# A change to a kernel

A Trainium2 kernel in Tile for eight cores. Each change is traced through the code before it is run; then its result is given, and at the end why.

## The inputs

From the reference program:

~~~python
D_MODEL = 1024
BATCH = 1
SEQ = 512
DEPTH = 2
GRID_W = 64
CTX_LEN = 256
HEAD_DIM = 64
NA_HEADS = 8
NA_WIDTH = NA_HEADS * HEAD_DIM
WIN_R = 8
WIN_C = 16
GQA_Q_HEADS = 8
GQA_KV_HEADS = 2
GQA_GROUP = GQA_Q_HEADS // GQA_KV_HEADS
GQA_WIDTH = GQA_Q_HEADS * HEAD_DIM
GQA_KV_WIDTH = GQA_KV_HEADS * HEAD_DIM
Q_BLOCK = 128
ROPE_THETA = 10000.0
ROT_AXIS = HEAD_DIM // 2
EPS = 1e-6
SPLIT_SIZES = (NA_WIDTH, NA_WIDTH, GQA_KV_WIDTH, GQA_KV_WIDTH,
               NA_WIDTH, GQA_WIDTH, NA_WIDTH, GQA_WIDTH, D_MODEL, D_MODEL)
KV_COLS = 2 * NA_WIDTH + 2 * GQA_KV_WIDTH
IN_COLS = sum(SPLIT_SIZES)
kernel_name = "hybrid_na_gqa_prefix_dit"
_drawn_inputs = setup_float32
def setup_float32(seed: int = 0) -> dict:
    key = jax.random.key(0)
    ks = jax.random.split(key, 16)
    f32 = jnp.float32
    nrm = lambda k, shape, s: jax.random.normal(k, shape, f32) * s
    return {
        "x": nrm(ks[0], (BATCH, SEQ, D_MODEL), 1.0),
        "c": nrm(ks[1], (BATCH, D_MODEL), 1.0),
        "ctx": nrm(ks[2], (BATCH, CTX_LEN, D_MODEL), 1.0),
        "c_ctx": nrm(ks[3], (D_MODEL,), 1.0),
        "w_ada": nrm(ks[4], (DEPTH, D_MODEL, 3 * D_MODEL), D_MODEL ** -0.5),
        "b_ada": nrm(ks[5], (DEPTH, 3 * D_MODEL), 0.02),
        "norm_g": 1.0 + nrm(ks[6], (DEPTH, D_MODEL), 0.05),
        "w_in": nrm(ks[7], (DEPTH, D_MODEL, IN_COLS), D_MODEL ** -0.5),
        "q_norm_a": 1.0 + nrm(ks[8], (DEPTH, HEAD_DIM), 0.05),
        "k_norm_a": 1.0 + nrm(ks[9], (DEPTH, HEAD_DIM), 0.05),
        "q_norm_b": 1.0 + nrm(ks[10], (DEPTH, HEAD_DIM), 0.05),
        "k_norm_b": 1.0 + nrm(ks[11], (DEPTH, HEAD_DIM), 0.05),
        "rpb": nrm(ks[12], (DEPTH, NA_HEADS, 2 * WIN_R - 1, 2 * WIN_C - 1), 0.1),
        "w_o_a": nrm(ks[13], (DEPTH, NA_WIDTH, D_MODEL), NA_WIDTH ** -0.5),
        "w_o_b": nrm(ks[14], (DEPTH, GQA_WIDTH, D_MODEL), GQA_WIDTH ** -0.5),
        "w_out": nrm(ks[15], (DEPTH, D_MODEL, D_MODEL), D_MODEL ** -0.5),
    }
def setup_float32(seed=0):
    import zlib
    import numpy as np
    out = dict(_drawn_inputs(seed))
    spreads = {}
    factors = {'b_ada': 3.645,
     'norm_g': 3.98,
     'q_norm_a': 8.0,
     'k_norm_a': 8.0,
     'q_norm_b': 8.0,
     'k_norm_b': 8.0,
     'rpb': 8.0}
    for name, (base, spread) in spreads.items():
        noise = np.random.default_rng([zlib.crc32(name.encode()), seed]).standard_normal(out[name].shape)
        drawn = base * np.exp(spread * noise) if base else spread * noise
        out[name] = __import__('jax').numpy.asarray(drawn.astype(out[name].dtype))
    for name, factor in factors.items():
        out[name] = (out[name] * factor).astype(out[name].dtype)
    return out
def setup_inputs():
    return {k: jnp.asarray(v).astype(jnp.bfloat16) for k, v in setup_float32(0).items()}
~~~

## The kernel

This version passes the check below.

~~~python
import numpy as np
import ml_dtypes
import concourse.tile as tile
import concourse.bass as bass
from concourse.libnrt import PhysicalAddress
from concourse.replica_groups import get_dma_mask_from_physical, logical_to_physical_core_id
from concourse import mybir
AF = mybir.ActivationFunctionType
OP = mybir.AluOpType
AX = mybir.AxisListType
BF, F32, F32R, F16 = mybir.dt.bfloat16, mybir.dt.float32, mybir.dt.float32r, mybir.dt.float16
ALL = ("core_a", "core_b", "hbm")
G = [list(range(8))]
SL = [(0, 3), (1, 5), (3, 7), (5, 8)]
XL = [(0, 4), (0, 6), (2, 8), (4, 8)]
XO = [0, 4, 10, 16]
NEG = -1e30
LO, HI, FULL = slice(0, 64), slice(64, 128), slice(0, 128)
def input_shard_spec():
    return {
        "ctx": (None, ALL, None),
        "w_ada": (None, None, ALL),
        "b_ada": (None, ALL),
        "rpb": (None, ALL, None, None),
    }
def _tables():
    cst = np.zeros((128, 512), np.float32)
    cst[:, 0:128] = np.eye(128)
    cst[:, 128:256] = 1.0 / 1024
    cst[0:64, 256:320] = 1.0 / 64
    cst[64:128, 320:384] = 1.0 / 64
    cst[0:64, 384:448] = np.eye(64)
    for h in range(2):
        for a in range(2):
            for j in range(16):
                cst[64 + a * 32 + h * 16 + j, 384 + 64 + h * 32 + a * 16 + j] = 1.0
    cst = cst.astype(ml_dtypes.bfloat16)
    inv = 1.0 / (10000.0 ** (np.arange(16, dtype=np.float32) / 16))
    rope = np.ones((64, 2, 72), np.float32)
    for a, sl in enumerate((slice(0, 8), slice(8, 72))):
        ang = np.arange(sl.stop - sl.start, dtype=np.float32)[None] * inv[:, None].astype(np.float32)
        for h in range(2):
            s = slice(h * 32 + a * 16, h * 32 + a * 16 + 16)
            rope[s, 0, sl] = np.cos(ang)
            rope[s, 1, sl] = np.sin(ang) if h == 0 else -np.sin(ang)
    p = np.arange(128)
    kc0 = (p // 64) * 8 + p % 8
    mask = np.full((128, 20, 8), NEG, np.float32)
    for kt in range(4):
        for s in range(*XL[kt]):
            qc = s * 8 + np.arange(8)
            cs = np.clip(qc - 8, 0, 48)
            kc = 16 * kt + kc0
            ok = (kc[:, None] >= cs[None]) & (kc[:, None] < cs[None] + 16)
            mask[:, XO[kt] + s - XL[kt][0], :] = np.where(ok, 0.0, NEG)
    late = np.zeros((128, 704), ml_dtypes.bfloat16)
    late[:, 0:256] = cst[:, 256:512]
    late[:, 256:416] = mask.reshape(128, 160).astype(ml_dtypes.bfloat16)
    late[64:128, 416:704] = rope.reshape(64, 144).view(ml_dtypes.bfloat16)
    return np.ascontiguousarray(cst[:, 0:256]), late.view(np.float32)
def kernel(tc, ins, outs):
    nc = tc.nc
    v, sc, gp, pe = nc.vector, nc.scalar, nc.gpsimd, nc.tensor
    out = outs[0]
    x, c, ctx, c_ctx = ins["x"], ins["c"], ins["ctx"], ins["c_ctx"]
    w_ada, b_ada, norm_g, w_in = ins["w_ada"], ins["b_ada"], ins["norm_g"], ins["w_in"]
    pid = nc.partition_id()
    cst_np, late_np = _tables()
    cst_d = nc.inline_tensor(cst_np, name="cst_d")
    late_d = nc.inline_tensor(late_np, name="late_d")
    zero_d = nc.inline_tensor(np.zeros((3, 47), ml_dtypes.bfloat16), name="zero_d")
    rscr = nc.dram_tensor("rscr", (1, 3 * 512), BF, kind="Internal")
    escr = nc.dram_tensor("escr", (2, 16, 15, 32), BF, kind="Internal")
    with tc.sbuf_pool(name="sb", bufs=1) as sb, tc.psum_pool(name="ps", bufs=1) as psp, \
            tc.manual_schedule():
        sc.preload_act_table_set("natural_log_exp_and_others")
        PS = psp.tile([128, 4096], F32, name="PS")
        def B(i):
            return PS[:, 512 * i:512 * i + 512]
        def T(shape, dt, name):
            return sb.tile(shape, dt, name=name)
        cv2 = T([128, 2, 8], BF, "cv2")
        wada = T([128, 2, 8, 384], BF, "wada")
        wsrc = w_ada.rearrange("l (p k) c -> l p k c", p=128)
        cst = T([128, 256], BF, "cst")
        latef = T([128, 352], F32, "late")
        late = latef[:].bitcast(BF)
        rows = T([32, 128], BF, "rows")
        rows2 = T([4, 128], BF, "rows2")
        xn_ = T([128, 1024], BF, "xn")
        xn = xn_[0:64]
        cn_ = T([128, 1024], BF, "cn")
        cn = cn_[0:32]
        nc.sync.dma_start(out=cv2[:, 0, :], in_=c[0, :].rearrange("(p k) -> p k", p=128))
        nc.scalar.dma_start(out=cv2[:, 1, :], in_=c_ctx[:].rearrange("(p k) -> p k", p=128))
        nc.sync.dma_start(out=wada[:, 0, 0:4], in_=wsrc[0, :, 0:4])
        nc.sync.dma_start(out=wada[:, 0, 4:8], in_=wsrc[0, :, 4:8])
        warm_ = T([128, 512], F16, "pt0")
        v.memset(rows[:], 0.0)
        v.memset(warm_[:], 0.0)
        gp.dma_start(out=rows[16:22, :], in_=b_ada[:, :].flatten().rearrange("(r p) -> r p", p=128))
        gp.dma_start(out=rows[0:16, :], in_=norm_g[:, :].flatten().rearrange("(r p) -> r p", p=128))
        gp.dma_start(out=bass.AP(rscr, 0, [[512, 3], [1, 47]]), in_=zero_d[:, :])
        gp.dma_start(out=bass.AP(rscr, 47, [[512, 2], [1, 465]]), in_=ins["rpb"][:, 0].rearrange("l a b -> l (a b)"))
        for r0, nm in ((0, "q_norm_"), (2, "k_norm_")):
            for i in range(2):
                gp.dma_start(out=rows2[r0:r0 + 2, 64 * i:64 * i + 64], in_=ins[nm + "ab"[i]][:, :])
        nc.scalar.dma_start(out=cst[:], in_=cst_d[:, :])
        nc.sync.dma_start(out=xn, in_=x[0].rearrange("(r c) d -> r c d", c=64)[:, bass.ds(pid * 8, 8), :])
        WC = {n: T([128, 8, w], BF, "WC" + n) for n, w in (("k", 128), ("q", 128), ("v", 128), ("z", 128), ("g", 256))}
        WF = {n: T([128, 8, w], F32R, "WF" + n) for n, w in (("k", 128), ("q", 128), ("v", 128), ("z", 128), ("g", 256))}
        WO = T([128, 8, 1024], BF, "WO")
        WOUT = T([128, 8, 1024], BF, "WOUT")
        COLS = {"k": [(0, 1, 64), (1024, 4, 64)], "q": [(1280, 1, 64), (1792, 1, 64)],
                "v": [(512, 1, 64), (1152, 4, 64)], "z": [(2304, 1, 64), (2816, 1, 64)],
                "g": [(3328, 1, 128), (4352, 1, 128)]}
        def load_win(l, names, part=(0, 1)):
            for nm in names:
                for i, (base, div, n) in enumerate(COLS[nm]):
                    if i not in part:
                        continue
                    off = (pid // div if div > 1 else pid) * n + base
                    nc.sync.dma_start(out=WC[nm][:, :, i * n:i * n + n],
                                      in_=w_in[l, :, bass.ds(off, n)].rearrange("(k p) c -> p k c", p=128))
        def conv(nm, e):
            if nm in "kq":
                e.tensor_copy(WF[nm][:, :, 0:64], WC[nm][:, :, 0:64])
                for h in range(2):
                    e.tensor_copy(WF[nm][:, :, 64 + 32 * h:96 + 32 * h].rearrange("p k (a j) -> p k a j", a=2),
                                  WC[nm][:, :, 64:128].rearrange("p k (a h j) -> p k h a j", a=2, h=2)[:, :, h])
            else:
                e.tensor_copy(WF[nm][:], WC[nm][:])
        def load_wo(l):
            for i in range(2):
                hs = slice(4 * i, 4 * i + 4)
                nc.sync.dma_start(out=WO[0:64, hs], in_=ins["w_o_a"][l].rearrange("(h p) c -> p h c", p=64)[:, hs])
                nc.sync.dma_start(out=WO[64:128, hs], in_=ins["w_o_b"][l].rearrange("(h p) c -> p h c", p=64)[:, hs])
        def load_wout(l):
            for i in range(4):
                hs = slice(2 * i, 2 * i + 2)
                nc.sync.dma_start(out=WOUT[:, hs], in_=ins["w_out"][l].rearrange("(k p) c -> p k c", p=128)[:, hs])
        nc.sync.dma_start(out=cn, in_=ctx[0])
        load_win(0, "kq")
        mask = late[:, 256:416].rearrange("p (s c) -> p s c", c=8)
        TB = [T([128, 8, 32], BF, f"TB{l}") for l in range(2)]
        def load_escr(l):
            nc.sync.dma_start(out=escr[l], in_=bass.AP(rscr, 39 + 512 * l, [[1, 16], [31, 15], [1, 32]]))
        def load_tb(l):
            for g2 in range(2):
                nc.sync.dma_start(out=TB[l][g2 * 64:g2 * 64 + 64].rearrange("p a b -> p (a b)"),
                                  in_=bass.AP(escr, (l * 16 + g2 * 8) * 480, [[32, 8], [480, 8], [1, 256]]))
        cf = T([128, 128], F32R, "cf")
        eps = T([128, 1], F32, "eps")
        vec = T([128, 32], F32, "vec")
        qkv = T([128, 4], F32, "qkv")
        rope = latef[:, 208:352].rearrange("p (f n) -> p f n", f=2)
        rg = T([128, 2, 2, 8], F32, "rg")
        XT = T([128, 8, 96], F32, "XT")
        XG = T([128, 8, 96], F32, "XG")
        c35 = T([128, 1], F32, "c35")
        QA, KA, QB, KB = (T([128, 768], F32R, n) for n in ("QA", "KA", "QB", "KB"))
        VA = T([128, 6, 128], F16, "VA")
        VB = T([128, 6, 128], F16, "VB")
        BIAS = T([128, 20, 8, 8], BF, "BIAS")
        MOD = [T([128, 8, 6], F32, f"MOD{l}") for l in range(2)]
        HF = [T([128, 8 * n, 8], F32R, f"HF{n}") for n in (64, 32)]
        AT = [T([128, 8, 96], F16, f"AT{l}") for l in range(2)]
        TG = [T([128, 8, 2, 96], F16, f"TG{l}") for l in range(2)]
        OUT_ = T([128, 8, 512], BF, "OUT")
        XR = xn_[:].bitcast(F32).rearrange("p (s f) -> p s f", s=8)
        xres = cn_[:].bitcast(F32)
        wfree = wada[:].rearrange("p a b c -> p (a b c)").bitcast(F32)
        gR = wfree[:, 0:512]
        gcol = wada[:].rearrange("p a b c -> p (a b c)")[:, 1024:2048].rearrange("p (i b m) -> p i b m", i=2, b=8)
        hv = [HF[q][:].rearrange("p (R t) b -> p R t b", R=8) for q in range(2)]
        ident, on1024, bd64 = cst[:, 0:128], cst[:, 128:256], cf[:]
        zt = T([128, 768], F32, "zt")
        rt = T([128, 2, 2, 512], F32, "rt")
        sq = T([128, 8, 96], BF, "sq")
        rs = T([128, 96], F32, "rs")
        ht = zt[:].rearrange("p (b t) -> p b t", b=8)
        hf = [T([128, n, 8], F32R, f"hf{n}") for n in (64, 32)]
        sqk = [T([128, 512], F32R, f"sqk{i}") for i in range(2)]
        rq = [T([128, 512], F32, f"rq{i}") for i in range(2)]
        pt = [warm_] + [T([128, 512], F16, f"pt{i}") for i in range(1, 6)]
        mm_ = T([128, 4], F32, "mm_")
        ma, mb, mc = (T([128, 4], BF, n) for n in ("ma", "mb", "mc"))
        mbc = T([128, 4], BF, "mbc")
        vt = T([128, 768], F16, "vt")
        sz = T([128, 768], F32, "sz")
        lnd = T([128, 768], F32, "lnd")
        t2 = [lnd[:, 0:512], zt[:, 0:512]]
        att = T([128, 768], F16, "att")
        tg = [T([128, 8, 2, n], F16, f"tg{n}") for n in (64, 32)]
        sg = [T([128, 512], F32, f"sg{i}") for i in range(2)]
        t1 = [t[:] for t in sg]
        m1 = [T([128, 4, 96], F16, f"m1{i}") for i in range(2)]
        m2 = [T([128, 4, 96], F16, f"m2{i}") for i in range(2)]
        mg = T([128, 8, 96], F16, "mg")
        xf = T([128, 8, 64], BF, "xf")
        xo = sq[:].rearrange("p b t -> p (b t)")[:, 0:512]
        v.memset(sz[:], 0.0)
        v.memset(lnd[:], 1.0)
        for e, t, q in ((v, QA, HI), (v, QB, LO), (gp, KA, HI), (gp, KB, LO)):
            e.tensor_copy(t[q, :], sz[q, :])
        gp.memset(BIAS[:], NEG)
        cs_ = T([128, 2, 8], F32, "cs_")
        ce = T([128, 2, 8], F32, "ce")
        chl = T([128, 4, 8], F16, "chl")
        v.memset(eps[:], 1e-6)
        v.memset(c35[:], 35.0)
        v.tensor_scalar(cs_[:], cv2[:], -1.0, 80.0, op0=OP.mult, op1=OP.min)
        sc.activation(ce[:], cs_[:], AF.Exp)
        sc.activation(KA[64:65, :], lnd[64:65, :], AF.Copy)
        sc.activation(KB[0:1, :], lnd[0:1, :], AF.Copy)
        v.tensor_scalar(ce[:], ce[:], 1.0, None, op0=OP.add)
        v.reciprocal(ce[:], ce[:])
        v.tensor_tensor(out=cs_[:], in0=cv2[:], in1=ce[:], op=OP.mult)
        v.tensor_copy(chl[:, 0:2], cs_[:])
        v.tensor_tensor(out=chl[:, 2:4], in0=cs_[:], in1=chl[:, 0:2], op=OP.subtract)
        def warm(n, lhsT, rhs, b=3):
            w = B(b)
            for i in range(n):
                pe.matmul(w[:, 0:rhs.free_size()], lhsT=lhsT, rhs=rhs, start=True, stop=True)
        v.memset(VA[:], 1.0)
        v.memset(VB[:], 1.0)
        warm(11, warm_[:, 0:128], warm_[:])
        shared = [t[:] for t in MOD + HF + AT + TG + [OUT_]] + [XR]
        with tc.collective(replica_groups=G, shared_outs=shared, sems=20) as cc:
            sems = iter(cc.sems)
            def bcast(dst, src, **kw):
                s = next(sems)
                inc = cc.remote_dma_broadcast_einops(dst, src, remote_sem=s, **kw)
                cc.wait_inc(s, inc, acquire=[dst])
            mods = {}
            def mod_part(l):
                mp = B(0 if l else 1)[:, 0:12].rearrange("p (b q) -> p b q", b=3)
                for b in range(3):
                    for k in range(8):
                        pe.matmul(mp[:, b], lhsT=wada[:, l, k, b * 128:b * 128 + 128], rhs=chl[:, :, k],
                                  start=(k == 0), stop=(k == 7))
                mm = T([128, 3, 4], F32, f"mm{l}")
                my = T([128, 3, 2], F32, f"my{l}")
                v.tensor_copy(mm[:], mp)
                v.tensor_tensor(out=my[:], in0=mm[:, :, 0:2], in1=mm[:, :, 2:4], op=OP.add)
                v.tensor_tensor(out=my[:], in0=my[:], in1=vec[:, 16 + 3 * l:19 + 3 * l].unsqueeze(2).to_broadcast([128, 3, 2]), op=OP.add)
                mods[f"my{l}"] = my
                bcast(MOD[l][:], my[:].rearrange("p a b -> p (a b)"), repeat="R p f -> S p R f")
            def mod_use(l):
                md = MOD[l][:].rearrange("p r (b q) -> p (r b) q", q=2)
                gs = T([128, 8, 2], F32, f"gs{l}")
                v.scalar_tensor_tensor(gs[:], md[:, 8:16], 1.0, vec[:, 8 * l:8 * l + 8].unsqueeze(2).to_broadcast([128, 8, 2]), op0=OP.add, op1=OP.mult)
                gth = T([128, 8, 2], F32, f"gth{l}")
                v.tensor_scalar(gth[:], md[:, 16:24], 0.5, None, op0=OP.mult)
                mods[l] = (md[:, 0:8], gs, gth)
            vps = B(4)
            pe.matmul(vps[:, 0:32], lhsT=rows[:], rhs=ident[0:32, 0:32], start=True, stop=True)
            v.tensor_copy(vec[:], vps[:, 0:32])
            mod_part(0)
            load_escr(0)
            load_win(0, "v", (0,))
            qb_ = T([128, 4], BF, "qb_")
            xps = PS[:, 2048:3072].rearrange("p (b t) -> p b t", b=8)
            for b in range(8):
                pe.matmul(xps[:, b, 0:64], lhsT=xn[:, b * 128:b * 128 + 128], rhs=ident[0:64, 0:64], start=True, stop=True)
            for b in range(8):
                pe.matmul(xps[:, b, 64:96], lhsT=cn[:, b * 128:b * 128 + 128], rhs=ident[0:32, 0:32], start=True, stop=True)
            for a, b in ((slice(0, 4), slice(4, 8)), (slice(4, 8), slice(0, 4))):
                sc.activation(sq[:, a], xps[:, a, 0:96], AF.Square)
                v.tensor_copy(XT[:, b], xps[:, b, 0:96])
            v.tensor_copy(WC["v"][0:1, 0, 64:65], mods["my0"][0:1, 0, 0:1])
            load_win(0, "v", (1,))
            nc.sync.dma_start(out=latef[:], in_=late_d[:, :])
            load_win(0, "z")
            load_tb(0)
            def make_qkv():
                v.tensor_copy(cf[:], late[:, 0:128])
                pr = B(6)
                pe.matmul(pr[:, 0:4], lhsT=rows2[:], rhs=ident[0:4, 0:4], start=True, stop=True)
                v.tensor_copy(qb_[:], pr[:, 0:4])
                pr2 = B(7)
                pe.matmul(pr2[:, 0:4], lhsT=late[:, 128:256], rhs=qb_[:], start=True, stop=True)
                v.tensor_scalar(qkv[:, 0:2], pr2[:, 0:2], 0.125, None, op0=OP.mult)
                v.tensor_copy(qkv[:, 2:4], pr2[:, 2:4])
            def scale_x(l, bs, q, e=v):
                s, n = (slice(64, 96), 32) if q else (slice(0, 64), 64)
                gs = mods[l][1]
                e.tensor_tensor(out=XG[:, bs, s], in0=XT[:, bs, s], in1=gs[:, bs, q:q + 1].to_broadcast([128, bs.stop - bs.start, n]), op=OP.mult)
            def norm_h(l):
                ms = B(1)
                for k in range(8):
                    pe.matmul(ms[:, 0:96], lhsT=on1024, rhs=sq[:, k], start=(k == 0), stop=(k == 7))
                sc.activation(rs[:], ms[:, 0:96], AF.Ln, bias=eps[:])
                sc.activation(rs[:], rs[:], AF.Exp, scale=-0.5)
                bc = lambda t, q, n: t[:, :, q:q + 1].to_broadcast([128, 8, n])
                if l == 0:
                    mod_use(0)
                    scale_x(0, slice(0, 8), 1)
                    xg0 = lambda: scale_x(0, slice(0, 8), 0)
                sh = mods[l][0]
                ctx_part = [(1, 0, slice(64, 96))]
                x_parts = [(0, 0, slice(0, 32)), (0, 32, slice(32, 64))]
                for q, t0, s in x_parts + ctx_part if l else ctx_part + x_parts:
                    if l == 0 and s.start == 0:
                        xg0()
                    d = hf[q][:, t0:t0 + 32].rearrange("p t b -> p b t")
                    v.tensor_tensor(out=ht[:, :, s], in0=XG[:, :, s], in1=rs[:, s].unsqueeze(1).to_broadcast([128, 8, 32]), op=OP.mult)
                    v.tensor_tensor(out=d, in0=ht[:, :, s], in1=bc(sh, q, 32), op=OP.add)
                def bcast_ctx():
                    bcast(hv[1].rearrange("p R t b -> p R (t b)"), hf[1][:].rearrange("p t b -> p (t b)"), repeat="R p f -> S p R f")
                if l == 0:
                    bcast_ctx()
                    conv("q", gp)
                for i in range(2):
                    ts = slice(32 * i, 32 * i + 32)
                    bcast(hv[0][:, :, ts].rearrange("p R t b -> p R (t b)"), hf[0][:, ts].rearrange("p t b -> p (t b)"), repeat="R p f -> S p R f")
                if l:
                    bcast_ctx()
                if l == 0:
                    warm(19, on1024, sq[:].rearrange("p b t -> p (b t)")[:, 0:512])
                    return
                wz = sq[:].rearrange("p b t -> p (b t)")[:, 0:512]
                warm(7, on1024, wz)
                xr = XR.rearrange("p s (b c) -> p s b c", b=8)
                xhl = t1[1].bitcast(BF).rearrange("p (i b s c) -> p i s b c", i=2, b=8, s=8)
                xhl_ = t1[1].bitcast(BF).rearrange("p (i b m) -> p i b m", i=2, b=8)
                v.tensor_copy(xhl[:, 0], xr)
                v.tensor_tensor(out=xhl[:, 1], in0=xr, in1=xhl[:, 0], op=OP.subtract)
                for dst, bank, src in ((gR, B(2), gcol), (xres, B(0), xhl_)):
                    if src is not gcol:
                        warm(3, on1024, wz)
                    for b in range(4):
                        for i in range(2):
                            for j in range(2):
                                pe.matmul(bank[64 * j:64 * j + 64, 128 * b:128 * b + 128], lhsT=src[:, i, 4 * j + b], rhs=ident, start=(i == 0), stop=(i == 1))
                    sc.activation(dst, bank, AF.Copy)
                warm(1, on1024, wz)
            def bias_tables(l):
                for kt in range(4):
                    s0, s1 = SL[kt]
                    o = XO[kt] + s0 - XL[kt][0]
                    n = s1 - s0
                    hi = 32 - (s0 - (2 * kt - 1)) * 8
                    src = TB[l][:, ::-1, hi - 8 * n:hi][:, :, ::-1].rearrange("p r (s c) -> p s r c", c=8)
                    gp.tensor_tensor(out=BIAS[:, o:o + n], in0=src,
                                     in1=mask[:, o:o + n].unsqueeze(2).to_broadcast([128, n, 8, 8]), op=OP.add)
            for l in range(2):
                cq = l == 0
                xc = lambda t: t[:, 0:512].rearrange("p (R t) -> p R t", R=8)
                if l == 0:
                    conv("k", gp)
                    norm_h(0)
                    conv("v", gp)
                    conv("z", gp)
                    bias_tables(0)
                    make_qkv()
                    sc.activation(WC["g"][0:1, 0, 0:1], HF[1][0:1, 0, 0:1].bitcast(F32), AF.Copy)
                    load_win(0, "g")
                    nc.sync.dma_start(out=wada[:, 1], in_=wsrc[1])
                    load_wo(0)
                    load_win(1, "kqvz")
                    load_wout(0)
                    load_escr(1)
                    load_tb(1)
                for j, gi in ((0, 2 + l), (1, l)):
                    v.tensor_scalar(rg[HI, j], rope[HI, :, 0:8], qkv[HI, gi:gi + 1], None, op0=OP.mult)
                    for a in range(2):
                        for i in range(2):
                            rr = rg[HI, j, a, 4 * i:4 * i + 4].unsqueeze(1).unsqueeze(3).to_broadcast([64, 8, 4, 8])
                            cc_ = rope[HI, a, 8:72].rearrange("p (s c) -> p s c", s=8).unsqueeze(2).to_broadcast([64, 8, 4, 8])
                            v.tensor_tensor(out=rt[HI, a, j, 256 * i:256 * i + 256].rearrange("p (s r c) -> p s r c", s=8, r=4),
                                            in0=rr, in1=cc_, op=OP.mult)
                def px(dst, nm, rhs, off=0):
                    for k in range(8):
                        pe.matmul(dst, lhsT=WF[nm][:, k, off:off + 128], rhs=rhs(k), start=(k == 0), stop=(k == 7))
                rc = lambda k: HF[1][:, :, k]
                rx = lambda i: (lambda k: hv[0][:, :, 32 * i:32 * i + 32, k])
                rfull = lambda k: HF[0][:, :, k]
                xi = lambda t, i: t.rearrange("p (R t) -> p R t", R=8)
                def kq(ps, rhs, q):
                    px(ps[:, 0:256], "k", rhs)
                    if q:
                        px(ps[:, 256:512], "q", rhs)
                def sumsq(n, i, r=None):
                    pe.matmul(B(5)[:, 0:n], lhsT=bd64, rhs=sqk[i % 2][:, 0:n], start=True, stop=True)
                    r = rq[i % 2][:, 0:n] if r is None else r
                    sc.activation(r, B(5)[:, 0:n], AF.Ln, bias=eps[:])
                    sc.activation(r, r, AF.Exp, scale=-0.5)
                def square(ps, n, i):
                    sc.activation(sqk[i % 2][:, 0:n], ps[:, 0:n], AF.Square)
                KQ = ((KA, KB, 2 + l, slice(0, 256)), (QA, QB, l, slice(256, 512)))
                def scale(dst, ps, r, cols, gi, part):
                    v.scalar_tensor_tensor(dst, ps[part, cols], qkv[part, gi:gi + 1], r[part, cols], op0=OP.mult, op1=OP.mult)
                r8 = lambda t: t.rearrange("p (R t) -> p R t", R=8)
                def scale3(dst, ps, r, cols, gi, part):
                    v.scalar_tensor_tensor(dst, r8(ps[part, cols]), qkv[part, gi:gi + 1], r8(r[part, cols]), op0=OP.mult, op1=OP.mult)
                def chunk(t, i, part):
                    return t[part, 0:512].rearrange("p (R h t) -> p R h t", R=8, h=2)[:, :, i, :]
                def rope_b(i, ps, raw=None):
                    o2 = lambda t: t.rearrange("p (a t) -> p a t", a=2)
                    a, b = slice(64, 96), slice(96, 128)
                    tb = lambda f, s: rt[s, f, :, 256 * i:256 * i + 256]
                    v.tensor_tensor(out=o2(t1[i][HI]), in0=o2(ps[HI]), in1=tb(0, HI), op=OP.mult)
                    e, ps = (v, ps) if raw is None else (gp, raw)
                    e.tensor_tensor(out=o2(t2[i][a]), in0=o2(ps[b]), in1=tb(1, b), op=OP.mult)
                    e.tensor_tensor(out=o2(t2[i][b]), in0=o2(ps[a]), in1=tb(1, a), op=OP.mult)
                    gp.tensor_tensor(out=t1[i][HI], in0=t1[i][HI], in1=t2[i][HI], op=OP.add)
                def rope_s(i, r):
                    for TA, TB_, gi, cols in KQ:
                        gp.tensor_tensor(out=chunk(TB_, i, HI), in0=r8(t1[i][HI, cols]), in1=r8(r[HI, cols]), op=OP.mult)
                def pieces(nm, out_, rhs, off, ks):
                    for k in ks:
                        pe.matmul(out_, lhsT=WF[nm][:, k, off:off + 128], rhs=rhs(k), start=(k == 0), stop=(k == 7))
                def sig_a(ps, e):
                    sc.activation(e, ps, AF.Relu, bias=c35[:])
                def sig_b(e):
                    sc.activation(e, e, AF.Exp, scale=-1.0, bias=c35[:])
                    sc.activation(e, e, AF.Ln, bias=1.0)
                def sig_c(dst, e):
                    sc.activation(dst, e, AF.Exp, scale=-1.0)
                def mrow(b, row, cm, e=None):
                    mr = B(b)
                    for t, m in enumerate(cm):
                        pe.matmul(mr[0:1, t * 128:t * 128 + 128], lhsT=m, rhs=ident, start=True, stop=True)
                def max_a(qt, b):
                    ps = B(b)
                    ks = range(max(0, 2 * qt - 1), min(8, 2 * qt + 3))
                    n = len(ks) * 64
                    q = QA[0:64, qt * 128:qt * 128 + 128]
                    k0 = min(ks[0], 4)
                    w0 = 0 if qt else 256
                    win = lambda a, b: ps[:, w0 + (a - k0) * 64:w0 + (b - k0) * 64]
                    pe.matmul(ps[:, 256 - w0:512 - w0], lhsT=q, rhs=KA[0:64, 512:768], start=True, stop=True)
                    pe.matmul(win(k0, k0 + 4), lhsT=q, rhs=KA[0:64, k0 * 64:k0 * 64 + 256], start=True, stop=False)
                    for kt in range(max(0, qt - 1), min(4, qt + 2)):
                        a, b = max(2 * kt, ks[0]), min(2 * kt + 2, ks[-1] + 1)
                        o = XO[kt] + 2 * qt - XL[kt][0]
                        pe.matmul(win(a, b), lhsT=BIAS[:, o:o + 2].rearrange("p a b c -> p (a b c)"),
                                  rhs=ident[:, a * 64 - kt * 128:b * 64 - kt * 128], start=False, stop=(b > ks[-1]))
                    r0 = (ks[0] - k0) * 64
                    v.reduce_max(ma[:, qt:qt + 1], ps[:, r0:r0 + 256 + n], axis=AX.X)
                def max_b(t, b, pc_):
                    q = QB[64:128, t * 128:t * 128 + 128]
                    pe.matmul(pc_, lhsT=q, rhs=KB[64:128, 512:768], start=True, stop=True)
                    pe.matmul(B(b), lhsT=q, rhs=KB[64:128, 0:512], start=True, stop=True)
                    v.reduce_max(mb[:, t:t + 1], B(b), axis=AX.X)
                def max_bc(t, ps):
                    v.reduce_max(mbc[:, t:t + 2], ps.rearrange("p (t k) -> p t k", t=2), axis=AX.X)
                def max_c(i, TQ, TK, part, b):
                    for t in range(2):
                        pe.matmul(B(b)[:, 256 * t:256 * t + 256], lhsT=TQ[part, 512 + t * 128:640 + t * 128], rhs=TK[part, 512:768], start=True, stop=True)
                def max_cr(i, b):
                    v.reduce_max(mc[:, 2 * i:2 * i + 2], B(b).rearrange("p (t k) -> p t k", t=2), axis=AX.X)
                def probs(i, b, TQ, TK, kt, q0, q1, bias):
                    n = q1 - q0
                    qs = q0 if n >= 256 else min(q0, 256)
                    st = B(b)[:, q0 - qs:q0 - qs + n]
                    pe.matmul(B(b)[:, 0:max(n, 256)], lhsT=TK[:, kt * 128:kt * 128 + 128], rhs=TQ[:, qs:qs + max(n, 256)], start=True, stop=(bias is None))
                    if bias is not None:
                        pe.matmul(st, lhsT=ident, rhs=bias, start=False, stop=True)
                    sc.activation(pt[i][:, 0:n], st, AF.Exp)
                KTS = (4, 5, 0, 1, 2, 3)
                def pa(i, b):
                    kt = KTS[i]
                    if kt < 4:
                        s0, s1 = SL[kt]
                        o = XO[kt] + s0 - XL[kt][0]
                        probs(i, b, QA, KA, kt, s0 * 64, s1 * 64, BIAS[:, o:o + s1 - s0].rearrange("p a b c -> p (a b c)"))
                    else:
                        probs(i, b, QA, KA, kt, 0, 512, None)
                def pva(i):
                    kt = KTS[i]
                    s0, s1 = SL[kt] if kt < 4 else (0, 8)
                    pe.matmul(oa[:, s0 * 64:s1 * 64], lhsT=VA[:, kt], rhs=pt[i][:, 0:(s1 - s0) * 64], start=(i == 0), stop=(i == 5))
                def pb(i, b):
                    probs(i, b, QB, KB, KTS[i], 0, 512, None)
                def pvb(i):
                    pe.matmul(ob[:, 0:512], lhsT=VB[:, KTS[i]], rhs=pt[i][:], start=(i == 0), stop=(i == 5))
                def inv(o_, num, den, cols):
                    sc.activation(lnd[num, cols], o_[den], AF.Ln)
                    sc.activation(lnd[num, cols], lnd[num, cols], AF.Exp, scale=-1.0)
                def gate(o_, num, cols):
                    v.tensor_tensor(out=sz[num, cols], in0=sz[num, cols], in1=o_[num], op=OP.mult)
                by_row = lambda t: t.rearrange("p (r s c) -> p s r c", r=8, s=8)
                by_col = lambda t: t.rearrange("p (s r c) -> p s r c", r=8, s=8)
                def post(num, cols):
                    f, g = (lambda t: t, lambda t: t) if cq else (by_row, by_col)
                    v.tensor_tensor(out=f(att[num, cols]), in0=g(lnd[num, cols]), in1=g(sz[num, cols]), op=OP.mult)
                nz = 768 if cq else 512
                X, XC = slice(0, 512), slice(512, 768)
                pc, p0, p1 = B(4), B(6), B(7)
                nc_ = 512 if cq else 256
                vt_, zw = PS[:, 0:768], PS[:, 1024:1792]
                raw = XG[:].rearrange("p b t -> p (b t)")[:, 0:512]
                half = lambda t, i: xi(t, 0)[:, :, 32 * i:32 * i + 32]
                zx = lambda i, ks: pieces("z", half(zw[:, X], i), rx(i), 0, ks)
                vx = lambda i, ks: pieces("v", half(vt_[:, X], i), rx(i), 0, ks)
                def scale_chunk(i, ps, r):
                    for TA, TB_, gi, cols in KQ:
                        scale3(chunk(TA, i, LO), ps, r, cols, gi, LO)
                    rope_s(i, r)
                if cq:
                    kq(pc, rc, cq)
                    square(pc, nc_, 0)
                    pieces("v", vt_[:, XC], rc, 0, range(0, 6))
                    sumsq(nc_, 0)
                    pieces("v", vt_[:, XC], rc, 0, range(6, 8))
                    kq(p0, rx(0), True)
                    square(p0, 512, 1)
                    sc.activation(raw[HI], p0[HI], AF.Copy)
                    for TA, TB_, gi, cols in KQ:
                        scale(TA[LO, XC], pc, rq[0], cols, gi, LO)
                        scale(TB_[HI, XC], pc, rq[0], cols, gi, HI)
                    pieces("z", zw[:, XC], rc, 0, range(0, 5))
                    px(p1[:, 0:256], "k", rx(1))
                    sumsq(512, 1)
                    rope_b(0, p0, raw)
                    px(p1[:, 256:512], "q", rx(1))
                    square(p1, 512, 0)
                    scale_chunk(0, p0, rq[1])
                    pieces("z", zw[:, XC], rc, 0, range(5, 8))
                    pieces("z", zw[:, X], rfull, 0, range(0, 2))
                    sumsq(512, 0)
                    rope_b(1, p1)
                    pieces("z", zw[:, X], rfull, 0, range(2, 8))
                    scale_chunk(1, p1, rq[0])
                else:
                    kq(p0, rx(0), True)
                    square(p0, 512, 1)
                    sc.activation(raw[HI], p0[HI], AF.Copy)
                    zx(0, range(0, 4))
                    sumsq(512, 1)
                    rope_b(0, p0, raw)
                    zx(0, range(4, 8))
                    kq(p1, rx(1), True)
                    square(p1, 512, 0)
                    scale_chunk(0, p0, rq[1])
                    zx(1, range(0, 4))
                    sumsq(512, 0)
                    rope_b(1, p1)
                    zx(1, range(4, 8))
                    kq(pc, rc, False)
                    square(pc, nc_, 1)
                    scale_chunk(1, p1, rq[0])
                    pieces("v", vt_[:, XC], rc, 0, range(0, 4))
                    rqc = vt[:].bitcast(F32)[:, 0:256]
                    sumsq(nc_, 1, rqc)
                    pieces("v", vt_[:, XC], rc, 0, range(4, 8))
                    scale(KA[LO, XC], pc, rqc, slice(0, 256), 2 + l, LO)
                    scale(KB[HI, XC], pc, rqc, slice(0, 256), 2 + l, HI)
                    vx(0, range(0, 8))
                zr = XG[:].rearrange("p b t -> p (b t)")
                sig_a(zw[:, 0:nz], zr[:, 0:nz])
                sc.activation(sz[:, 0:nz], zr[:, 0:nz], AF.Exp, scale=-1.0, bias=c35[:])
                sc.activation(sz[:, 0:nz], sz[:, 0:nz], AF.Ln, bias=1.0)
                sc.activation(sz[:, 0:nz], sz[:, 0:nz], AF.Exp, scale=-1.0)
                if l == 0:
                    conv("g", gp)
                gp.tensor_scalar(zr[:, 0:nz], zr[:, 0:nz], -35.0, None, op0=OP.add)
                gp.tensor_tensor(out=sz[:, 0:nz], in0=sz[:, 0:nz], in1=zr[:, 0:nz], op=OP.mult)
                gks = iter([(h, k) for h in range(2) for k in range(8)])
                gb = B(6) if cq else B(1)
                def fill(n):
                    for i, (h, k) in zip(range(n), gks):
                        pieces("g", gb if h else B(3), rfull, 128 * h, [k])
                def values(a, b):
                    if cq:
                        pieces("v", vt_[:, X], rfull, 0, range(a, b))
                    else:
                        vx(1, range(a, b))
                oa, ob, oc = B(0), B(2), B(1)
                if cq:
                    values(0, 3)
                hot = lambda n, b=3: None if cq else warm(n, on1024, sq[:].rearrange("p b t -> p (b t)")[:, 0:512], b)
                hot(2)
                for t in range(4):
                    max_a(t, 4 + t)
                max_b(0, 4, B(2)[:, 0:256])
                max_b(1, 5, B(2)[:, 256:512])
                max_bc(0, B(2))
                values(3, 5) if cq else values(0, 3)
                mrow(7, None, [ma[:, t:t + 1] for t in range(4)])
                sc.activation(QA[64:65, X], B(7)[0:1, :], AF.Copy, scale=-1.0)
                max_b(2, 4, B(3)[:, 0:256])
                values(5, 7) if cq else values(3, 8)
                max_b(3, 5, B(3)[:, 256:512])
                max_bc(2, B(3))
                v.tensor_tensor(out=mb[:], in0=mb[:], in1=mbc[:], op=OP.max)
                if cq:
                    values(7, 8)
                sc.activation(vt[:], vt_, AF.Copy)
                pa(0, 6)
                pa(1, 7)
                vp = vt_.rearrange("p (t c) -> p t c", t=6)
                for t in range(6):
                    pe.matmul(vp[:, t], lhsT=vt[:, t * 128:t * 128 + 128], rhs=ident, start=True, stop=True)
                sc.activation(VA[:, :, 0:64], vp[:, :, 0:64], AF.Copy)
                sc.activation(VB[:, :, 64:128], vp[:, :, 64:128], AF.Copy)
                mrow(4, None, [mb[:, t:t + 1] for t in range(4)])
                v.tensor_scalar(QB[0:1, X], B(4)[0:1, :], -1.0, None, op0=OP.mult)
                pa(2, 6)
                pa(3, 7)
                fill(1)
                pva(0)
                pva(1)
                pa(4, 6)
                pa(5, 7)
                fill(1)
                pva(2)
                pb(0, 4)
                if cq:
                    max_c(0, QA, KA, LO, 5)
                    max_cr(0, 5)
                    max_c(1, QB, KB, HI, 1)
                    max_cr(1, 1)
                pva(3)
                pb(1, 6)
                pva(4)
                pva(5)
                gate(oa, LO, X)
                v.reciprocal(lnd[LO, 0:256], oa[HI, 0:256])
                pb(2, 7)
                if cq:
                    mrow(1, None, [mc[:, t:t + 1] for t in range(4)])
                    sc.activation(QA[64:65, XC], B(1)[0:1, 0:256], AF.Copy, scale=-1.0)
                pvb(0)
                pb(3, 5)
                if cq:
                    sc.activation(QB[0:1, XC], B(1)[0:1, 256:512], AF.Copy, scale=-1.0)
                fill(int(cq))
                pvb(1)
                pb(4, 4)
                fill(int(cq))
                pvb(2)
                pb(5, 6)
                fill(int(cq))
                pvb(3)
                if cq:
                    ptc = [T([128, 512], F16, f"ptc{i}") for i in range(2)]
                    for i, b in ((0, 5), (1, 7)):
                        for j, (TQ, TK) in enumerate(((QA, KA), (QB, KB))):
                            pe.matmul(B(b)[:, 256 * j:256 * j + 256], lhsT=TK[:, 512 + i * 128:640 + i * 128], rhs=TQ[:, XC], start=True, stop=True)
                pvb(4)
                pvb(5)
                if cq:
                    for i, b in ((0, 5), (1, 7)):
                        sc.activation(ptc[i][:], B(b), AF.Exp)
                sc.activation(lnd[LO, 256:512], oa[HI, 256:512], AF.Ln)
                sc.activation(lnd[HI, X], ob[LO], AF.Ln)
                sc.activation(lnd[LO, 256:512], lnd[LO, 256:512], AF.Exp, scale=-1.0)
                sc.activation(lnd[HI, X], lnd[HI, X], AF.Exp, scale=-1.0)
                gate(ob, HI, X)
                post(LO, X)
                post(HI, X)
                bcast(AT[l][:, :, 0:64], att[:, X].rearrange("p (s f) -> p s f", s=8), rearrange="R p S f -> S p R f")
                if cq:
                    for j, V_ in enumerate((VA, VB)):
                        for i in range(2):
                            pe.matmul(oc[:, 256 * j:256 * j + 256], lhsT=V_[:, 4 + i], rhs=ptc[i][:, 256 * j:256 * j + 256], start=(i == 0), stop=(i == 1))
                    inv(oc[:, 0:256], LO, HI, XC)
                    inv(oc[:, 256:512], HI, LO, XC)
                    gate(oc[:, 0:256], LO, XC)
                    gate(oc[:, 256:512], HI, XC)
                    post(LO, XC)
                    post(HI, XC)
                    bcast(AT[l][:, :, 64:96], att[:, XC].rearrange("p (s f) -> p s f", s=8), rearrange="R p S f -> S p R f")
                v3 = lambda t: t.rearrange("p (s f) -> p s f", s=8)
                fill(16)
                if cq:
                    sc.activation(tg[0][:, :, 0, :], v3(B(3)), AF.Tanh, scale=0.5)
                    sc.activation(tg[0][:, :, 1, :], v3(gb), AF.Tanh, scale=0.5)
                    bcast(TG[l][:, :, :, 0:64], tg[0][:], rearrange="R p S j f -> S p R j f")
                else:
                    tgl = tg[0][:].rearrange("p r j f -> p (r j f)").rearrange("p (j f) -> p j f", j=2)
                    for j, ps in ((0, B(3)), (1, gb)):
                        sc.activation(by_row(tgl[:, j]), by_col(ps), AF.Tanh, scale=0.5)
                        bcast(TG[l][:, :, j, 0:64], tgl[:, j].rearrange("p (s f) -> p s f", s=8), rearrange="R p S f -> S p R f")
                if cq:
                    for j in range(2):
                        px(B(2)[:, 256 * j:256 * j + 256], "g", rc, 128 * j)
                    sc.activation(tg[1][:].rearrange("p s j f -> p j s f"), B(2).rearrange("p (j s f) -> p j s f", j=2, s=8), AF.Tanh, scale=0.5)
                    bcast(TG[l][:, :, :, 64:96], tg[1][:], rearrange="R p S j f -> S p R j f")
                    sc.activation(WC["g"][0:1, 0, 0:1], tg[1][0:1, 0, 0, 0:1], AF.Copy)
                    sc.activation(WC["g"][0:1, 0, 128:129], tg[1][0:1, 0, 0, 0:1], AF.Copy)
                    load_win(1, "g")
                if l == 0:
                    sc.preload_act_table_set("natural_log_exp_and_others")
                    mod_part(1)
                    GT = XG
                    for q, sl in ((0, slice(0, 64)), (1, slice(64, 96))):
                        gp.tensor_copy(GT[:, :, sl], mods[0][2][:, :, q:q + 1].to_broadcast([128, 8, sl.stop - sl.start]))
                    for nm in "kqvz":
                        conv(nm, gp)
                n = 96 if cq else 64
                oo = [[B(b).rearrange("p (b t) -> p b t", b=4) for b in bs] for bs in ((5, 7), (4, 6))]
                for b in range(8):
                    for h in range(8):
                        for i, r in ((0, LO), (1, HI)):
                            pe.matmul(oo[b // 4][i][:, b % 4, 0:n], lhsT=WO[r, h, b * 128:b * 128 + 128], rhs=AT[l][r, h, 0:n], start=(h == 0), stop=(h == 7))
                    if b % 4 == 3:
                        i = b // 4
                        bs = slice(4 * i, 4 * i + 4)
                        v.scalar_tensor_tensor(m1[i][:, :, 0:n], TG[l][:, bs, 0, 0:n], 1.0, oo[i][0][:, :, 0:n], op0=OP.add, op1=OP.mult)
                        v.scalar_tensor_tensor(m2[i][:, :, 0:n], TG[l][:, bs, 1, 0:n], 1.0, oo[i][1][:, :, 0:n], op0=OP.add, op1=OP.mult)
                        v.tensor_tensor(out=mg[:, bs, 0:n], in0=m1[i][:, :, 0:n], in1=m2[i][:, :, 0:n], op=OP.add)
                if l == 0:
                    mod_use(1)
                    g1 = mods[1][2][:, :, 0:1].to_broadcast([128, 8, 64])
                    v.tensor_copy(gcol[:, 0], g1)
                    v.tensor_tensor(out=gcol[:, 1], in0=g1, in1=gcol[:, 0], op=OP.subtract)
                    OT = [B(i)[:, 0:384].rearrange("p (b t) -> p b t", b=4) for i in range(2)]
                    for kh in range(2):
                        for b in range(8):
                            for k in range(4 * kh, 4 * kh + 4):
                                pe.matmul(OT[b // 4][:, b % 4], lhsT=WOUT[:, k, b * 128:b * 128 + 128], rhs=mg[:, k], start=(k == 0 and b % 4 == 0), stop=(k == 7 and b % 4 == 3))
                            if kh and b % 4 == 3:
                                i = b // 4
                                bs = slice(4 * i, 4 * i + 4)
                                t = lnd[:, 384 * i:384 * i + 384].rearrange("p (b t) -> p b t", b=4)
                                v.tensor_tensor(out=t, in0=OT[i], in1=GT[:, bs], op=OP.mult)
                                v.tensor_tensor(out=XT[:, bs], in0=XT[:, bs], in1=t, op=OP.add)
                                sc.activation(sq[:, bs], XT[:, bs], AF.Square)
                                for q in range(2):
                                    scale_x(1, bs, q, gp)
                                v.tensor_copy(t1[0].rearrange("p (r b c) -> p b r c", r=8, b=8)[:, bs], XT[:, bs, 0:64].rearrange("p b (r c) -> p b r c", r=8))
                    bcast(XR, t1[0].rearrange("p (s f) -> p s f", s=8), rearrange="R p S f -> S p R f")
                else:
                    for kh in range(2):
                        for c_ in range(2):
                            cs = slice(256 * c_, 256 * c_ + 256)
                            for k in range(4 * kh, 4 * kh + 4):
                                for j in range(2):
                                    pe.matmul(B(c_)[64 * j:64 * j + 64, 0:256], lhsT=mg[:, k, 0:64], rhs=WOUT[:, k, 512 * j + 256 * c_:512 * j + 256 * c_ + 256],
                                              start=(k == 0), stop=(k == 7))
                            if kh:
                                v.tensor_tensor(out=lnd[:, cs], in0=B(c_)[:, 0:256], in1=gR[:, cs], op=OP.mult)
                                v.tensor_tensor(out=xo[:, cs], in0=lnd[:, cs], in1=xres[:, cs], op=OP.add)
                    osem = [next(sems) for c_ in range(2)]
                    for arm in tc.SwitchCoreId([mybir.EngineType.Pool, mybir.EngineType.SP, mybir.EngineType.Activation]):
                        rank = arm.logical % 8
                        phys = lambda r: logical_to_physical_core_id(arm.logical - rank + r, arm.node_id_4, trn_type="TRN2")
                        dst = PhysicalAddress.from_phys(phys(0), node_id=arm.node_id_4)
                        cs = [slice(256 * c_, 256 * c_ + 256) for c_ in range(2)]
                        for c_ in range(2):
                            cc.remote_dma(OUT_[:, rank, cs[c_]], xo[:, cs[c_]], remote_sem=osem[c_], pid=dst.pnc, routing_id=dst.rid,
                                          dma_engine_mask=get_dma_mask_from_physical(arm.pa.phys, dst.phys))
                        if rank == 0:
                            inc = sum(get_dma_mask_from_physical(phys(r), dst.phys).bit_count() for r in range(8))
                            for c_ in range(2):
                                cc.wait_inc(osem[c_], inc, acquire=[OUT_[:, :, cs[c_]]])
                                for j in range(2):
                                    (nc.sync if j else nc.scalar).dma_start(out=out[0, :, 512 * j + 256 * c_:512 * j + 256 * c_ + 256].rearrange("(S q) d -> q S d", q=64),
                                                                            in_=OUT_[64 * j:64 * j + 64, :, cs[c_]])
                if l == 0:
                    norm_h(1)
                    bias_tables(1)
                    conv("g", gp)
                    gp.tensor_copy(WO[0:1, 0, 0:1], HF[0][0:1, 511, 0:1].bitcast(F32))
                    load_wo(1)
                    load_wout(1)
~~~

## The check

Each version is built for the chip and then run in the instruction-level simulator with its race detector on. The run must end, and the outputs must be finite and agree with the reference within bounds. A version can fail by a data race, a semaphore race, a deadlock, NaN or inf, wrong values, a read of memory that it has not written, or a refusal by the build. The simulator fills memory that was never written with NaN and refuses most reads of bytes that still belong to an earlier tile. Tile gives a tile its slot at its first write; tiles of one tag take their slots in the order in which the code first writes them, while other ready work may be reordered; a deadlock over slots is found when the kernel is built. The race detector takes semaphore waits and drains, with what follows from them, as order. Queue order serves between TensorE's matmuls and transposes, except in the row-tile case below; on another engine it does not order a compute instruction's write after an earlier compute instruction's read, whatever the distance. It also counts as data races, when nothing orders them, two engines on one PSUM bank and 32-partition quadrant, reads included; two matmuls from different row tiles of one tiling mode into one bank and quadrant; and two Pool instructions in which different Q7 cores both read or both write the same 16 partitions, the cores being counted from each operand's start partition. A wait on an engine's compute instruction covers its earlier compute instructions. Most reads of SBUF or PSUM bytes last written under another tensor's name are refused, padding included.

## Change 1, to the kernel above

~~~diff
--- before.py
+++ after.py
@@ -538,17 +538,15 @@
                     zx(1, range(0, 4))
                     sumsq(512, 0)
                     rope_b(1, p1)
-                    zx(1, range(4, 8))
                     kq(pc, rc, False)
                     square(pc, nc_, 1)
                     scale_chunk(1, p1, rq[0])
-                    pieces("v", vt_[:, XC], rc, 0, range(0, 4))
+                    zx(1, range(4, 8))
                     rqc = vt[:].bitcast(F32)[:, 0:256]
                     sumsq(nc_, 1, rqc)
-                    pieces("v", vt_[:, XC], rc, 0, range(4, 8))
+                    pieces("v", vt_[:, XC], rc, 0, range(0, 8))
                     scale(KA[LO, XC], pc, rqc, slice(0, 256), 2 + l, LO)
-                    scale(KB[HI, XC], pc, rqc, slice(0, 256), 2 + l, HI)
-                    vx(0, range(0, 8))
+                    vx(0, range(0, 4))
                 zr = XG[:].rearrange("p b t -> p (b t)")
                 sig_a(zw[:, 0:nz], zr[:, 0:nz])
                 sc.activation(sz[:, 0:nz], zr[:, 0:nz], AF.Exp, scale=-1.0, bias=c35[:])
@@ -572,17 +570,18 @@
                 if cq:
                     values(0, 3)
                 hot = lambda n, b=3: None if cq else warm(n, on1024, sq[:].rearrange("p b t -> p (b t)")[:, 0:512], b)
-                hot(2)
                 for t in range(4):
                     max_a(t, 4 + t)
+                    if t == 1 and not cq:
+                        scale(KB[HI, XC], pc, rqc, slice(0, 256), 2 + l, HI)
                 max_b(0, 4, B(2)[:, 0:256])
                 max_b(1, 5, B(2)[:, 256:512])
                 max_bc(0, B(2))
-                values(3, 5) if cq else values(0, 3)
+                values(3, 5) if cq else vx(0, range(4, 8))
                 mrow(7, None, [ma[:, t:t + 1] for t in range(4)])
                 sc.activation(QA[64:65, X], B(7)[0:1, :], AF.Copy, scale=-1.0)
                 max_b(2, 4, B(3)[:, 0:256])
-                values(5, 7) if cq else values(3, 8)
+                values(5, 7) if cq else values(0, 8)
                 max_b(3, 5, B(3)[:, 256:512])
                 max_bc(2, B(3))
                 v.tensor_tensor(out=mb[:], in0=mb[:], in1=mbc[:], op=OP.max)
@@ -618,7 +617,7 @@
                 pva(4)
                 pva(5)
                 gate(oa, LO, X)
-                v.reciprocal(lnd[LO, 0:256], oa[HI, 0:256])
+                v.reciprocal(lnd[LO, 0:384], oa[HI, 0:384])
                 pb(2, 7)
                 if cq:
                     mrow(1, None, [mc[:, t:t + 1] for t in range(4)])
@@ -645,12 +644,11 @@
                 if cq:
                     for i, b in ((0, 5), (1, 7)):
                         sc.activation(ptc[i][:], B(b), AF.Exp)
-                sc.activation(lnd[LO, 256:512], oa[HI, 256:512], AF.Ln)
+                inv(oa[:, 384:512], LO, HI, slice(384, 512))
                 sc.activation(lnd[HI, X], ob[LO], AF.Ln)
-                sc.activation(lnd[LO, 256:512], lnd[LO, 256:512], AF.Exp, scale=-1.0)
                 sc.activation(lnd[HI, X], lnd[HI, X], AF.Exp, scale=-1.0)
+                post(LO, X)
                 gate(ob, HI, X)
-                post(LO, X)
                 post(HI, X)
                 bcast(AT[l][:, :, 0:64], att[:, X].rearrange("p (s f) -> p s f", s=8), rearrange="R p S f -> S p R f")
                 if cq:
~~~

### Trace

1. Hunks in order.
   - Hunk 1 (layer 1, `cq` false): `zx(1, range(4, 8))` (bank 2) moves behind `kq(pc, rc, False)` (bank 4), `square` and `scale_chunk(1, ...)`. The ctx `v` pieces (bank 1, columns 512:768) become one run. The `scale(KB[HI, XC], pc, ...)` line leaves. `vx(0)` (bank 0) is cut to k 0..3.
   - Hunk 2: `hot(2)` (bank 3) goes. The KB scale reappears inside the `max_a` loop after t == 1. `vx(0, range(4, 8))` replaces `values(0, 3)`, and `values(0, 8)` replaces `values(3, 8)`.
   - Hunk 3: the reciprocal covers `lnd[LO, 0:384]`, formerly 0:256.
   - Hunk 4: `inv(oa[:, 384:512], LO, HI, slice(384, 512))` replaces the Ln/Exp pair on 256:512, and `post(LO, X)` moves ahead of `gate(ob, HI, X)`.
   - No semaphore, tag or shape changes.

2. Does the split of `zx(1)` break an accumulation group? `zw[:, X]` is PS columns 1024:1536, which is bank 2. The first half has `start` at k = 0, and the second half resumes at k = 4. Between them PE issues `sumsq` (bank 5), `kq(pc)` (bank 4), and nothing in bank 2. The Trainium skill's PSUM page says a `first_mm` matmul clears written-bits over its own 2 KiB bank and quadrants only, so k = 4 still finds its bits set. It adds correctly and ends with `stop` at k = 7, before `sig_a(zw...)`. The halves i = 0 and i = 1 share the bank, but half 0 was complete before half 1 started, so the cleared bits of half 0 do not matter. Closed.

3. Does the split of `vx(0)` break in bank 0? Order on PE for layer 1: ctx `v` k 0..7 in bank 1, `vx(0)` k 0..3 in bank 0, then `max_a` in banks 4 to 7, `max_b` in banks 4 and 5 with `pc_` in bank 2, then `vx(0)` k 4..7, then `mrow(7)`, `max_b(2, 4, B(3)...)`, then `vx(1)` k 0..7. No start falls in bank 0 between k = 3 and k = 4. `vx(1)` starts only after `vx(0)` has stopped. All 16 pieces are issued before `sc.activation(vt[:], vt_, AF.Copy)`. Bank 1's group is likewise complete. Closed.

4. Removing `hot(2)`: it wrote bank 3 with warming products from `sq`. The later `max_b(2, 4, B(3)[:, 0:256])` starts its own group with `start=True`, so nothing needs the removed writes. `hot` is still defined and unused. Nothing follows from this.

5. The moved KB scale: who holds `pc` when it runs? `pc, p0, p1 = B(4), B(6), B(7)`. `kq(pc, rc, False)` writes raw ctx k into bank 4 columns 0:256. The scale is `v.scalar_tensor_tensor(dst, ps[part, cols], qkv[part, gi:gi + 1], r[part, cols], ...)`, with part HI and cols 0:256, so it reads B(4) partitions 64:128, columns 0:256.
   Loop trips: `max_a(t, 4 + t)`.
   - t = 0 uses bank 4.
   - t = 1 uses bank 5, then the scale is issued.
   - t = 2 uses bank 6.
   - t = 3 uses bank 7.
   
   So bank 4 was touched by t = 0 before the read.

6. Might t = 0 leave columns 0:256 alone? With qt = 0: `ks = range(0, 3)`, n = 192, `k0 = min(0, 4)` = 0, and `w0 = 0 if qt else 256` gives 256. The first matmul is `pe.matmul(ps[:, 256 - w0:512 - w0], lhsT=q, rhs=KA[0:64, 512:768], start=True, stop=True)`, that is ps[:, 0:256], all 128 partitions because `q` has 128 columns. The window goes to ps[:, 256:512]. The ctx logits of branch a therefore land on exactly columns 0:256, over the raw k rows. `start=True` overwrites.

7. Does any order put the scale's read before that write? The scale is traced after the matmul, and the dependencies follow traced accesses: the matmul is the last writer of those PSUM bytes, so the vector read waits for it. The KA scale stays before the loop and reads LO correctly; it also gives the matmul its `KA[0:64, 512:768]`. The KB read, by contrast, takes logits. As an ordered read after a write it is not a race, and the bank conflict on bank 4 is held apart by the same dependency. All bytes belong to the one tile `PS`, so no refusal of another tile's bytes arises either.

8. What does the wrong read yield? `KB[HI, 512:768]` becomes S[64 + d, key] × rqc × k_norm instead of k[d, key] × rqc × k_norm. `rqc` was formed from the true `square(pc, ...)` before the loop, so it is intact. The logits are finite. With q entries near 1 (factor 8 × 0.125) and k entries near 8, S has a spread near 64, against raw k of about 5. The ctx keys of branch b thus grow about tenfold and point in meaningless directions.
   `max_b` then reads `KB[64:128, 512:768]`, `pb(0)` and `pb(1)` take ctx kt 4 and 5 from the same bytes, and the softmax leans on these false keys. `ob`, `att[HI]`, AT[1] and the final output change on every core.

9. Would it overflow first? The row maximum is taken from the same wrong KB and subtracted through `QB[0:1]`, so exponents stay near zero up to the bf16 rounding of `mb`. Logits around 800 spread have row maxima of some 2000 to 4000, where bf16 steps by 16 and rounding costs at most 8; exp(8) is about 2981, below fp16's largest value. Only rows past 4096, rounded by more than 11, could overflow. That is possible but not shown.

10. Hunk 3 and hunk 4: the reciprocal reads `oa[HI, 0:384]` in bank 0 after `pva(5)` on the same group, and writes `lnd[LO, 0:384]`. `inv` fills `lnd[LO, 384:512]` from oa HI, so 0:512 is complete before `post(LO, X)`. `post(LO)` reads `sz[LO]`, already gated by `gate(oa, LO, X)`; `gate(ob, HI, X)` touches only `sz[HI]`, and `post(HI)` follows it. The operands are one PSUM input each on VectorE, legal. Both layers come out the same. Closed.

11. Forecast: the groups, the reciprocal split and the reordered `post` hold. The KB scale reads bank 4 after `max_a(0, 4)` has replaced its columns 0:256, on every schedule, in layer 1. The run should end with finite outputs whose grouped-query branch attends to false prefix keys; a rare overflow is the lesser alternative.

Verdict before the run: it gives wrong values (chance of passing: 3 in 100).

### Result

The version produced NaN or inf.

~~~text
concourse.bass_interp.WorkerFailure: Worker process crashed during simulation: 1 (exit code 1), 3 (exit code 1), 7 (exit code 1)
Worker 1 raised bass_rust.NonfiniteError: pt0_123 has 1 nonfinite elements, 0.00152587890625%
(The other workers' errors are in this exception's `raised`, and on stderr.)
~~~

## Trying a fix

Steps 5 to 9 found it. `pt0_123` is `pt[0]`; 0.00152587890625% of its 128 x 512 elements is one. Likely `pb(0, 4)` wrote it: key tile 4 uses the false `KB[HI, XC]`, and fp16 overflowed after bf16 rounding in `mb`. The scale needs bank 4 intact until read.

~~~diff
--- before.py
+++ after.py
@@ -572,5 +572,5 @@
                 hot = lambda n, b=3: None if cq else warm(n, on1024, sq[:].rearrange("p b t -> p (b t)")[:, 0:512], b)
                 for t in range(4):
-                    max_a(t, 4 + t)
+                    max_a(t, 4 + (t + 1) % 4)
                     if t == 1 and not cq:
                         scale(KB[HI, XC], pc, rqc, slice(0, 256), 2 + l, HI)
~~~

`max_a` now takes banks 5, 6, 7 and 4, so the KB scale after t == 1 still reads raw k before t == 3 overwrites it, and its delay stays. Banks 5 to 7 hold only finished work there. Each later `max_b` or `mrow` in a reused bank waits for the `reduce_max` before it, which also orders the row tiles. The bank order changes in layer 0 too, where nothing relies on it. A second hidden fault is the small remaining risk. Chance of passing: 91 in 100.

The patched version passed the check.

The run confirms that the scale needed bank 4 intact; it does not show which write of `pt0` overflowed, and the patched version was not run on a chip. The patch cures the fault and keeps the delayed KB scale. It gives up the old bank order in layer 0 as well, where `pc` was already read. Placing the scale ahead of the loop would also serve, but would lose the delay. The other hunks passed only together, so none is proven alone.

## Why change 1 failed

An ordered read returns whatever the last traced write left: the dependency that follows from the code's order makes the logits in `pc` certain instead of making the read safe. Before the change, the scale stood ahead of the whole `max_a` loop, so bank 4 still held the raw ctx keys.

A chip would be harmed too: the printed order feeds it the same false keys, hence wrong values or inf (not run).

The trace in hindsight. Steps 5 to 8 reach the real cause; step 9 and the forecast in step 11 chose the wrong way for it to show. Step 9 put row maxima at "some 2000 to 4000", then called overflow "possible but not shown"; step 11 ranked it as rare. It had the threshold right: past 4096, a rounding of more than 11. What it left unchecked was the number of chances. There are 512 query rows against 256 false ctx keys, 131072 logits per core on eight cores, and a single element suffices, because the check fails on NaN or inf on the way, before any comparison of values.

With step 9's own spread near 800, 4096 lies about five spreads out, and the false keys, whose lengths `rqc` no longer normalises, can widen the tail. `ma, mb, mc` declared `BF` and `pt` declared `F16` made this visible before the run. The spread itself is a rough estimate, so the printed code made overflow a serious prospect without making it certain.

To carry over. When a read of a PSUM bank is moved into a loop that reuses banks, check each trip's bank against it; if false logits then enter an exponential, judge the extreme over all rows and cores against the bf16 maximum's step and the fp16 limit, not the typical row.
